# A change to a kernel

A Trainium2 kernel in raw Bass. Each change is traced through the code before it is run; then its result is given, and at the end why.

## The inputs

From the reference program:

~~~python
D_MODEL = 1024
BATCH = 1
SEQ = 128
DEPTH = 2
DEC_BATCH = 1
DEC_SEQ = 128
PAST_LEN = 128
GRID_W = 64
MA_HEADS = 4
MA_DK = 128
MA_DV = 128
MA_CHUNK = 64
NA_HEADS = 8
NA_DH = 64
NA_KR_MAX = 8
NA_KC = 16
NA_QB = 16
NA_KB = NA_QB + NA_KC
CTX_QBLOCK = 128
HG_HEADS = 4
HG_DK = 128
HG_DV = 128
HG_CHUNK = 32
BRANCH_W = 512
MA_W = MA_HEADS * MA_DK
NA_W = NA_HEADS * NA_DH
HG_W = HG_HEADS * HG_DK
N_GROUPS = 4
EXP_PER_GROUP = 4
N_EXPERTS = N_GROUPS * EXP_PER_GROUP
TOP_K_INNER = 2
D_EXPERT = 512
ROPE_BASE = 10000.0
LN_EPS = 1e-5
RMS_EPS = 1e-6
DEEPNORM_ALPHA = (2 * DEPTH) ** 0.25
DEEPNORM_BETA = (8 * DEPTH) ** -0.25
IN_SIZES = (MA_W, MA_W, MA_HEADS * MA_DV, MA_HEADS * MA_DV,
            MA_HEADS, MA_HEADS, MA_HEADS, MA_HEADS,
            NA_W, NA_W, NA_W,
            HG_W, HG_W, HG_W, HG_HEADS * HG_DV, HG_HEADS * HG_DV,
            D_MODEL, D_MODEL, D_MODEL)
N_IN = sum(IN_SIZES)
kernel_name = "hybrid_mlstm_natten_hgrn2_hmoe_diffusion_step"
~~~

The reference program's inputs, by name, type and shape:

~~~text
x_prompt: float32 [1, 128, 1024]
x_sample: float32 [1, 128, 1024]
c: float32 [1, 1024]
cache_na_k: float32 [1, 2, 8, 128, 64]
cache_na_v: float32 [1, 2, 8, 128, 64]
state_mlstm_C: float32 [1, 2, 2, 4, 128, 128]
state_mlstm_n: float32 [1, 2, 2, 4, 128]
state_mlstm_m: float32 [1, 2, 2, 4]
state_hgrn: float32 [1, 2, 2, 4, 128, 128]
c_ctx: float32 [1024]
w_mod: float32 [2, 1024, 6144]
b_mod: float32 [2, 6144]
w_in: float32 [2, 1024, 9232]
b_in: float32 [2, 9232]
mlstm_fbias: float32 [2, 2, 4]
hgrn_lb_logits: float32 [2, 2, 512]
na_rpb: float32 [2, 8, 15, 31]
w_branch: float32 [2, 3, 512, 1024]
w_out: float32 [2, 1024, 1024]
ln_g: float32 [2, 2, 1024]
ln_b: float32 [2, 2, 1024]
w_rg: float32 [2, 1024, 4]
w_re: float32 [2, 1024, 16]
w_e1: float32 [2, 16, 1024, 512]
w_e3: float32 [2, 16, 1024, 512]
w_e2: float32 [2, 16, 512, 1024]
~~~

## The kernel

This version passes the check below. Parts that the changes do not touch are left out, as marked.

~~~python
from contextlib import ExitStack
import numpy as np
import concourse.bass as bass
from concourse import mybir
F32 = mybir.dt.float32
U8 = mybir.dt.uint8
I32 = mybir.dt.int32
ALU = mybir.AluOpType
ACT = mybir.ActivationFunctionType
X = mybir.AxisListType.X
P = 128
D = 1024
DEPTH = 2
G = 2
KT = D // P
W = 512
HEADS = 4
# ... lines 18 to 20 left out
NE = 16
# ... lines 22 to 29 left out
RING = 3
SLOT = KT * W
N_MOD, N_IN, N_BR, N_OUT = 12, 18, 3, 2
MOD_SLOT = list(range(N_MOD))
IN_SLOT = [N_MOD + c for c in range(N_IN)]
FIRST_EXPERT_SLOT = N_MOD + N_IN + N_BR + N_OUT
SLOTS = FIRST_EXPERT_SLOT + 3 * NE
CAP = P // 2
PASSES = G * P // CAP
STEPS = PASSES * NE
assert N_IN % RING == 0
CF_F, CF_B, CQ, CI, AQ, AK, AV, AO, BQ, BK, BV, CG = range(12)
CHUNK_COL = [3600, 4112, 4624, 5136, 0, 512, 1024, 1536, 2064, 2576, 3088, 5648] + [6160 + W * j for j in range(6)]
GATES_COL = 2048
GATE_BUF = [CF_F, CF_B, CQ, CI, AQ, AK]
# ... lines 45 to 54 stand in the diff
def mod_row(vec, half_, g):
    return 2 * (2 * vec + half_) + g
def ring_order(l):
# ... lines 58 to 65 stand in the diff
AT = [{item: i for i, item in enumerate(order)} for order in RING_ORDER]
FIRST_EXPERT = [len(order) for order in RING_ORDER]
BASE = [sum(n + PASSES * 3 * NE for n in FIRST_EXPERT[:l]) for l in range(DEPTH)]
EMPTY = [sum(item[0] == "none" for item in order) for order in RING_ORDER]
def stream_slot(kind, l, i):
    at = {"mod": MOD_SLOT, "in": IN_SLOT}.get(kind, list(range(N_MOD + N_IN + (N_BR if kind == "out" else 0), SLOTS)))
    return l * SLOTS + at[i]
def fields(sizes):
    at, out = 0, {}
    for name, n in sizes:
# ... lines 76 to 86 stand in the diff
BIG_LDATA = LDATA["b_rows"][0]
H_ROUNDS = []
for _g in range(G):
    H_ROUNDS += [("prep", _g, 0), ("silu", _g, 0), ("turn", _g, 0)] + [("level", _g, i) for i in range(NL + 1)]
    H_ROUNDS += [("keys", _g, 0)] * (_g == 0) + [("out", _g, 0)]
H_ROUNDS += [("gate", 0, 0), ("gate", 1, 0)]
# ... lines 93 to 99 stand in the diff
    for _p in range(2):
        T_ROUNDS += [("na_scores", _g, _p), ("na_probs", _g, _p), ("na_out", _g, _p)]
NH, NT = len(H_ROUNDS), len(T_ROUNDS)
# ... lines 103 to 115 stand in the diff
    return {"prep": [(CQ, g)], "out": [(CI, g)], "gate": [(CG, g)]}.get(kind, [])
def t_needs(r):
    kind, g, _ = r
    return {"turn": [(AK, g)], "read_f": [(AV, g)], "gate": [(AO, g)], "na_turn": [(BK, g)], "na_out": [(BV, g)]}.get(kind, [])
# ... lines 120 to 126 stand in the diff
    ctx = ExitStack()
    with ctx:
        def sb(name, shape, dt=F32):
            return ctx.enter_context(nc.sbuf_tensor(name, shape, dt))
        def sem(name):
            return ctx.enter_context(nc.semaphore(name))
        ring = sb("ring", [P, RING, SLOT])
        bias_ring = sb("bias_ring", [P, RING, W])
        fullest = sb("fullest", [P, 1], I32)
        const = sb("const", [P, CONST_USED])
        ldata = sb("ldata", [P, N_LDATA])
# ... lines 138 to 143 stand in the diff
        rows = sb("rows", [P, DEPTH, W])
        row_mem = nc.dram_tensor("row_mem", (DEPTH, MROWS * W), F32, kind="Internal").ap()
        mod = sb("mod", [P, DEPTH, 4, MROWS])
        hbuf = sb("hbuf", [P, 13 * W])
        o_norm = sb("o_norm", [P, G, W])
# ... lines 149 to 151 left out
        K_F, Q_B, Q_F, K_B = range(4)
# ... lines 153 to 169 left out
        em = tbuf[:, 0:2 * W].rearrange("p (d n) -> p d n", d=2)
        dg = tbuf[:, 2 * W:4 * W].rearrange("p (d n) -> p d n", d=2)
        am = tbuf[:, 4 * W:5 * W]
        qTa = tbuf[:, 5 * W:6 * W]
        kTa = tbuf[:, 6 * W:7 * W]
        hs = tbuf[:, 7 * W:8 * W]
# ... lines 176 to 180 left out
        lb_e = chf[:, 20 * W:24 * W].rearrange("p (d j n) -> p d j n", d=2, j=DEPTH)
# ... lines 182 to 197 left out
        def small(*shape):
            n = int(np.prod(shape))
            a = small_at[0]
            small_at[0] += n
            v = sm[:, a:a + n]
            if len(shape) == 2:
                v = v.rearrange("p (a b) -> p a b", a=shape[0])
            if len(shape) == 3:
                v = v.rearrange("p (a b c) -> p a b c", a=shape[0], b=shape[1])
            return v
# ... lines 208 to 210 left out
        lf = small(2, G, 4)
        bc = small(2, G, 4)
        mx = small(2, G, 4)
        mt = small(2, G, 4)
        wi = small(2, G, 4)
# ... lines 216 to 221 stand in the diff
        n_mx = small(4)
        n_mb = small(4)
        n_sum = small(2, 4)
        bn6 = small(G, 2, 6)
        bn2 = small(G, 2)
# ... lines 227 to 234 left out
        psum = ctx.enter_context(nc.psum_tensor("psum", [P, 8, W], F32))
        PJ, EX, PP, T = 0, 2, 4, 6
# ... lines 237 to 240 left out
        def bank(b, n=1):
            return psum[:, b, :] if n == 1 else psum[:, b:b + n, :]
        def heads(ap):
            return ap.rearrange("p (h n) -> p h n", h=HEADS)
# ... lines 245 to 247 left out
        def totals(half):
            if half == 1:
                return f_T
            at = 9 * W + 2 * (W - 2 * W // half)
# ... lines 252 to 258 left out
        def over_cols(ap, n=P):
            return ap.unsqueeze(2).to_broadcast([P, 4, n])
        def c_(name):
            a, n = CONST[name]
            return const[:, a:a + n]
        def l_(name):
            a, n = LDATA[name]
            return ldata[:, a:a + n]
        ident = c_("ident")
        ones = c_("ones").to_broadcast([P, P])
# ... lines 269 to 272 left out
        C0 = l_("C0").rearrange("p (d h n) -> p d h n", d=2, h=HEADS)
        S0 = l_("S0").rearrange("p (d h n) -> p d h n", d=2, h=HEADS)
        sig = l_("b_rows")
        fold = c_("fold")
        rpb = l_("rpb").rearrange("p (a n) -> p a n", a=2)
# ... lines 278 to 286 stand in the diff
        slot_loaded = [sem(f"slot_loaded{i}") for i in range(RING)]
        bias_loaded = [sem(f"bias_loaded{i}") for i in range(RING)]
        slot_used = sem("slot_used")
        ln_loaded = sem("ln_loaded")
# ... lines 291 to 297 left out
        rows_added = sem("rows_added")
        cols_filled = sem("cols_filled")
        x_ready = sem("x_ready")
        xt_filled = sem("xt_filled")
        xt_read, xt_read_act = sem("xt_read"), sem("xt_read_act")
        mod_ready = sem("mod_ready")
# ... lines 304 to 307 left out
        proj_read = sem("proj_read")
# ... lines 309 to 312 left out
        t_pe, t_act, t_dve, t_pool = sem("t_pe"), sem("t_act"), sem("t_dve"), sem("t_pool")
# ... lines 314 to 362 left out
        class Chain:
            def __init__(self, eng, s, per, index=0):
                self.eng, self.s, self.per, self.index, self.n = eng, s, per, index, 0
            def __call__(self, ins, alone=None):
                self.n += 1
                ins.then_inc(self.s, 1)
                self.eng.wait_ge(self.s, self.index * self.per + self.n)
                if alone is not None:
                    self.eng.sem_inc(alone, 1)
            def close(self):
                assert self.n <= self.per, (self.s, self.n)
                if self.n < self.per:
                    self.eng.sem_inc(self.s, self.per - self.n)
        def proj(l, c, g):
# ... lines 377 to 383 stand in the diff
            return p * (3 * NE) + e * 3 + (BASE[l] + RING + FIRST_EXPERT[l] + j + 1)
        def arrived_e(l, p, e):
            return p * (NE * 16) + e * 16 + ((BASE[l] + FIRST_EXPERT[l]) // RING + 1) * 16
        def step(l, p, e):
            return l * STEPS + p * NE + (e + 1)
        def credit(eng, counts):
            for s, per in counts:
                eng.sem_inc(s, per)
# ... lines 392 to 425 left out
        def _(sp):
            def load(l, i):
# ... lines 428 to 430 left out
                if kind == "none":
                    sp.sem_inc(slot_loaded[j], 16)
                else:
                    sp.dma_start(ring[:, j, :], dram["stream"][stream_slot(kind, item_l, n)]).then_inc(slot_loaded[j], 16)
            def load_early(i):
                m = (EARLY_MOD[0] + EARLY_MOD[1])[i]
                sp.dma_start(early_slot[i], dram["stream"][stream_slot("mod", 0, m)]).then_inc(early_loaded[i], 16)
            def norm_and_gates(l, sub):
                r = mod_row(GATE[sub], 0, 0)
                sp.dma_start(lnb, dram["ln"][l * 2 + sub]).then_inc(ln_loaded, 16)
                sp.wait_ge(rows_stored, l * 16 + 16)
                sp.dma_start(gate_b.rearrange("p a n -> p (a n)"),
                             row_mem[l, r * W:(r + 2 * G) * W].unsqueeze(0).to_broadcast([P, 2 * G * W])).then_inc(ln_loaded, 16)
# ... lines 444 to 456 stand in the diff
                    load(l, i)
                    if kind == "in":
                        sp.wait_ge(proj_read, l * (2 * N_IN) + (2 * c + 2))
                        sp.dma_start(bias_ring[:, c % RING, :], dram["b_in"][l * N_IN + c]).then_inc(bias_loaded[c % RING], 16)
                    if (kind, c, l) == ("in", 0, 0):
# ... lines 462 to 467 stand in the diff
                    if (kind, c, l) == ("in", 0, 1):
                        sp.wait_ge(ldata_free, l + 1)
                        layer_data(l)
                        bounds_data()
                    if (kind, c) == ("branch", 0):
                        sp.wait_ge(h_dve, l * NH + NH)
                        sp.wait_ge(h_act, l * NH + NH)
                        sp.wait_ge(h_pool, l * NH + NH)
                        sp.wait_ge(state_stored, l * N_STATE + N_STATE)
                        norm_and_gates(l, 0)
                sp.wait_ge(x_ready, l * 4 + 4)
# ... lines 479 to 499 left out
        def _(pe):
# ... lines 501 to 503 left out
            def slot(l, *item):
                i = AT[l][item]
                pe.wait_ge(slot_loaded[i % RING], arrived(l, i))
                return ring[:, i % RING, :].rearrange("p (k n) -> p k n", k=KT)
# ... lines 508 to 511 left out
            def turn_x(l, sub, g, at):
                pe.wait_ge(x_ready, l * 4 + (2 * sub + g + 1))
                for b in range(2):
                    turn(at + b, x[:, g, b * W:(b + 1) * W]).then_inc(xt_filled, 1)
            def x_turned(l, sub, g):
                pe.wait_ge(xt_read, l * 4 + (2 * sub + g + 1))
                pe.wait_ge(xt_read_act, l * 4 + (2 * sub + g + 1))
            def mod_products(w, m, b, start, stop):
                for k in range(KT):
                    j = k % 4
                    mm = pe.matmul(psum[MROWS * j:MROWS * (j + 1), b, :], scZ[:, k, ZC - 2 * m:ZC - 2 * m + MROWS], w[:, k, :],
                                   start=(start and k < 4), stop=(stop and k >= 4))
                return mm
            def early_mod(part):
                for i in range(2):
                    n = 2 * part + i
# ... lines 528 to 534 stand in the diff
                for k in range(KT):
                    j = k % 4
                    mm = pe.matmul(psum[MROWS * j:MROWS * (j + 1), b, 0:G * P], w[:, k, :], hT[:, k, :], start=(k < 4), stop=(k >= 4))
                return mm
            def narrow_tokens(n, b, at):
                for g in range(G):
                    mm = pe.matmul(psum[:, b, at + g * n:at + (g + 1) * n], parts[:, g * P:(g + 1) * P], fold[:, 0:n], start=True, stop=True)
                return mm
# ... lines 543 to 549 stand in the diff
                def h_round(n):
                    kind, g, i = H_ROUNDS[n]
                    if n:
                        pe.wait_ge(h_act, l * NH + n)
                        pe.wait_ge(h_dve, l * NH + n)
                        pe.wait_ge(h_pool, l * NH + n)
                    if kind in ("prep", "silu", "gate"):
                        pe.sem_inc(h_pe, 1)
                    if kind == "turn":
                        turn(EX, ch[:, g, CQ, :])
                        turn(EX + 1, ch[:, g, CF_F, :])
                        turn(PP, ch[:, g, CF_B, :]).then_inc(h_pe, 1)
                    if kind == "level":
                        for h in range(HEADS):
                            hp = slice(h * P, (h + 1) * P)
# ... lines 565 to 570 left out
                    if kind == "out":
                        pe.wait_ge(proj_read, proj(l, CI, g))
                        if g == 0:
                            for d in range(2):
                                for h in range(HEADS):
                                    hp = slice(h * P, (h + 1) * P)
                                    pe.matmul(psum[:, EX + d, hp], k_tok[:, d, hp], ch[:, g, CI, hp], start=True, stop=True)
                        for h in range(HEADS):
                            hp = slice(h * P, (h + 1) * P)
# ... lines 580 to 584 left out
                def t_round(n):
# ... lines 586 to 593 left out
                    tiles = [slice(h * P, (h + 1) * P) for h in range(HEADS)]
# ... lines 595 to 602 left out
                    if kind in ("max", "decay"):
                        for d in range(2):
                            mm = pe.matmul(bank(T + d), ones, dg[:, d, :], start=True, stop=True)
                    if kind == "turn":
                        turn(T, ch[:, g, AQ, :])
                        mm = turn(T + 1, ch[:, g, AK, :])
# ... lines 609 to 634 stand in the diff
                    if kind == "na_turn":
                        turn(T, ch[:, g, BQ, :])
                        mm = turn(T + 1, ch[:, g, BK, :])
                    if kind == "na_cache":
                        mm = turn(T, l_("ck"))
# ... lines 640 to 674 left out
                def before_first_chunk(q):
                    g, part = q // 2, q % 2
                    if l == 0:
                        if part == 0:
                            pe.wait_ge(xt_read, g + 1)
# ... lines 680 to 686 stand in the diff
                for q in ([0, 2, 1, 3] if l == 0 else [0, 1, 2, 3]) + list(range(4, QUARTERS)):
                    c, g, part = q // 4, (q // 2) % 2, q % 2
# ... lines 689 to 720 stand in the diff
                    w = slot(l, "branch", l, b).rearrange("p k n -> p (k n)").rearrange("p (k n) -> p k n", k=BT)
# ... lines 722 to 728 stand in the diff
                        for hf in range(2):
                            if b:
                                pe.wait_ge(br_added, l * 12 + (4 * (b - 1) + 2 * g + hf + 1))
                            for k in range(BT):
                                mm = pe.matmul(bank(BR_BANK[g] + hf), brT[:, b % 2, k, g * P:(g + 1) * P],
                                               w[:, k, hf * W:(hf + 1) * W], start=(k == 0), stop=(k == BT - 1))
                            mm.then_inc(slot_used if (g, hf) == (1, 1) else br_filled, 1)
# ... lines 736 to 756 left out
                def hold_clock(n):
                    for _ in range(n):
                        pe.matmul(bank(5), ident, const[:, 0:W], start=True, stop=True)
# ... lines 760 to 847 left out
                    return n_fullest
                def no_pass():
                    pe.wait_ge(slot_used, used_e(l, 1, 0, -1))
                    pe.sem_inc(slot_used, (PASSES - 1) * 3 * NE)
# ... lines 852 to 858 stand in the diff
            credit(act, ACT_STEP)
            act.preload_act_table_set("natural_log_exp_and_others")
# ... lines 861 to 867 stand in the diff
                    ins = act.activation(hT[:, 4 + j, g * P:(g + 1) * P], psum[:, at + 1, j * P:(j + 1) * P], ACT.Identity,
                                         scale=scale, bias=shift)
                ins.then_inc(xt_read_act, 1)
# ... lines 871 to 878 stand in the diff
                    if kind == "prep":
                        act.wait_ge(proj_read, proj(l, CQ, g))
                        act.activation(hsig, ch[:, g, CF_F:CQ + 1, :].rearrange("p c n -> p (c n)"), ACT.Exp, scale=-1.0)\
# ... lines 882 to 884 left out
                        act.activation(hsig, hsig, ACT.Exp, scale=-1.0).then_inc(h_exp, 1)
                        act.sem_inc(h_act, 1)
                    elif kind == "silu":
                        act.sem_inc(h_act, 1)
                    elif kind == "turn":
                        act.activation(f_T, bank(EX + 1, 2), ACT.Copy).then_inc(h_forget, 1)
                        act.activation(qk[:, K_F::3, :], bank(EX + 1, 2), ACT.Copy, scale=-1.0, bias=1.0).then_inc(h_act, 1)
# ... lines 892 to 916 left out
                def t_round(n):
# ... lines 918 to 926 left out
                    elif kind == "decay":
                        act.wait_ge(t_half, half(l, n))
                        act.wait_ge(t_pool, l * NT + n)
                        for d in range(2):
                            for h in range(HEADS):
                                hp = slice(h * P, (h + 1) * P)
# ... lines 933 to 1065 left out
        @block.vector
        def _(dve):
            tt, ts, stt = dve.tensor_tensor, dve.tensor_scalar, dve.scalar_tensor_tensor
            dve.sem_inc(ldata_free, 1)
# ... lines 1070 to 1076 stand in the diff
            dve.wait_ge(dve_tick, 2)
            dve.reciprocal(mod_scratch, mod_scratch).then_inc(dve_tick, 1)
            dve.wait_ge(dve_tick, 3)
            tt(scZ[:, :, ZC:ZC + G], scT[:, :, :], mod_scratch, ALU.mult).then_inc(silu_c, 1)
# ... lines 1081 to 1100 stand in the diff
                        dve.wait_ge(early_filled, part + 1)
                        if part:
                            dve.wait_ge(rows_added, part)
# ... lines 1104 to 1112 stand in the diff
                    link(ts(c_("iota"), c_("iota"), 1.0, None, ALU.add))
                    dve.wait_ge(x_loaded, 16)
                def h_round(n):
                    kind, g, i = H_ROUNDS[n]
                    dve.wait_ge(h_pe, l * NH + (n + 1))
                    if kind == "prep":
                        dve.wait_ge(h_exp, l * (3 * G) + (2 * g + 1))
                        ts(hsig, hsig, 1.0, LN_MAX, ALU.add, ALU.min).then_inc(h_plus, 1)
                        dve.sem_inc(h_dve, 1)
# ... lines 1122 to 1133 left out
                    elif kind == "level":
                        if i == 0:
                            tt(heads(att), heads(bank(PP)), over_heads(ident), ALU.mult).then_inc(h_dve, 1)
                        else:
                            ins = widen(dve, slice(Q_F, K_B + 1), 1 << (i - 1), 1)
# ... lines 1139 to 1157 left out
                def t_round(n):
# ... lines 1159 to 1179 left out
                    elif kind == "max":
# ... lines 1181 to 1183 left out
                        tt(mx[:, :, g, :], mx[:, :, g, :], m0[:, :, g, :], ALU.max).then_inc(t_dve, 1)
                    elif kind == "decay":
                        for d in range(2):
                            ins = tt(heads(em[:, d, :]), over_heads(mask[1 - d]), heads(bank(T + d)), ALU.subtract)
                            if g == 0:
                                last = (P - 1) * (1 - d)
                                ins = tt(ws[:, d, :], ig[:, d, g, :], heads(bank(T + d))[:, :, last], ALU.subtract)
                        ins.then_inc(t_half, 1)
                        dve.wait_ge(t_act, l * NT + (n + 1))
                        dve.sem_inc(t_dve, 1)
                    elif kind == "turn":
                        dve.tensor_copy(qTa, bank(T)).then_inc(t_dve, 1)
                    elif kind == "scores":
# ... lines 1197 to 1223 stand in the diff
                        dve.wait_ge(t_back, l * 3 + (g + 2))
                        ts(am, am, 1.0, LN_MAX, ALU.add, ALU.min).then_inc(t_half, 1)
                        dve.wait_ge(t_act, l * NT + (n + 1))
                        tt(ch[:, g, AO, :], am, hs, ALU.mult).then_inc(t_dve, 1)
                    elif kind == "na_turn":
                        dve.tensor_copy(na_kT, bank(T + 1)).then_inc(t_dve, 1)
                    elif kind == "na_cache":
                        dve.tensor_copy(na_cT, bank(T)).then_inc(t_dve, 1)
                    elif kind == "na_scores":
# ... lines 1233 to 1248 left out
                        dve.reciprocal(n_sum[:, 0, :], n_sum[:, 0, :]).then_inc(t_dve, 1)
                    elif kind == "na_probs":
                        dve.tensor_copy(na_pT[:, 0, :], bank(T)).then_inc(t_dve, 1)
                    elif kind == "na_out":
                        o = ch[:, g, BQ, :].rearrange("p (j a n) -> p j a n", j=4, a=2)[:, :, i, :]
                        tt(o, psum[:, T, 0:4 * NAD].rearrange("p (j n) -> p j n", j=4), over_cols(n_sum[:, 0, :], NAD), ALU.mult)\
                            .then_inc(t_dve, 1)
                    else:
# ... lines 1257 to 1264 stand in the diff
                    if q % 2:
                        if g:
                            dve.wait_ge(slot_used, used(l, AT[l]["in", l, c]))
# ... lines 1268 to 1283 stand in the diff
                    for g in range(G):
                        for hf in range(2):
                            n = 2 * g + hf
                            if n == 3:
                                dve.wait_ge(slot_used, used(l, AT[l]["branch", l, b]))
# ... lines 1289 to 1344 left out
                sums = psum[:, T, 0:3 * NE].rearrange("p (a n) -> p a n", a=3)
# ... lines 1346 to 1364 left out
                def pick(n, e):
                    for g in range(G):
                        ins = ts(e_pick[:, g, :], c_("iota"), rank[:, g, bass.ds(e, 1)], None, ALU.is_equal)
                    ins.then_inc(pick_ready, 1)
                def select(n, e):
                    for g in range(G):
                        ins = ts(e_sel[:, g, :].rearrange("p (a n) -> p a n", a=2), c_("iota").unsqueeze(1).to_broadcast([P, 2, CAP]),
# ... lines 1372 to 1377 left out
                def silu(n):
# ... lines 1379 to 1429 left out
                link.close()
        @block.gpsimd
        def _(pool):
            tt = pool.tensor_tensor
# ... lines 1434 to 1440 stand in the diff
                    if kind == "turn":
                        pool.wait_ge(h_act, l * NH + (n + 1))
                        tt(k_sum, qk[:, K_F, :], qk[:, K_B, :], ALU.add).then_inc(h_pool, 1)
                    elif kind == "level" and i:
# ... lines 1445 to 1447 left out
                        ins = widen(pool, slice(K_F, Q_B + 1), half_, 0)
                        if i < NL:
                            ins.then_inc(h_widened, 1)
                            pairs = totals(half_).rearrange("p d (m s) -> p d m s", s=2)
                            ins = tt(totals(2 * half_), pairs[:, :, :, 0], pairs[:, :, :, 1], ALU.mult)
# ... lines 1453 to 1455 left out
                def diagonal(v, g):
                    for d in range(2):
                        ins = tt(heads(dg[:, d, :]), over_heads(ident), over_cols(v[:, d, g, :]), ALU.mult)
                    return ins
                def t_round(n):
# ... lines 1461 to 1471 left out
                    elif kind == "decay" and g == 1:
                        pool.wait_ge(proj_read, proj(l, AK, 1))
                        halves_ = lambda v: v.rearrange("p (h a b n) -> p h a b n", h=4, a=2, b=2)
                        sin = c_("sin").rearrange("p (a b n) -> p a b n", a=2, b=2)
                        for c in (AQ, AK):
                            v = ch[:, 1, c, :]
                            tt(heads(am), heads(v), over_heads(c_("cos")), ALU.mult)
                            for b in range(2):
                                ins = tt(halves_(hs)[:, :, :, b, :], halves_(v)[:, :, :, 1 - b, :],
                                         sin[:, :, b, :].unsqueeze(1).to_broadcast([P, 4, 2, 32]), ALU.mult)
                            link(ins)
                            ins = tt(v, am, hs, ALU.add)
# ... lines 1484 to 1486 left out
                    elif kind == "read_b" and g == 0:
                        pool.sem_inc(pool_tick, 1)
                        link(pool.tensor_scalar(ws, ws, QSCALE, None, ALU.mult))
                        for d in range(2):
                            ins = tt(heads(dg[:, d, :]), heads(ch[:, 0, AK, :]), over_cols(ws[:, d, :]), ALU.mult)
# ... lines 1492 to 1494 left out
                def lower_bounds():
                    assert DEPTH == 2
                    pool.wait_ge(lb_top, l + 1)
                    for j in range(DEPTH):
                        ins = tt(lb_e[:, :, j, :], lb_e[:, :, j, :], lb_m, ALU.subtract)
# ... lines 1500 to 1544 left out
    cos, sin = np.zeros((P, 2, 2, quarter), np.float32), np.zeros((P, 2, 2, quarter), np.float32)
# ... lines 1546 to 1575 left out
    ldata = np.zeros((DEPTH, P, N_LDATA), np.float32)
# ... lines 1577 to 1621 left out
    const = constants()
# ... lines 1623 to 1636 left out
    dram = {k[3:]: nc.dram_tensor(k, a.shape, mybir.dt.from_np(a.dtype), kind="ExternalInput").ap() for k, a in arrays.items()}
# ... lines 1638 to 1643 left out
~~~

## The check

Each version is built for the chip and then run in the instruction-level simulator with its race detector on. The run must end, and the outputs must be finite and agree with the reference within bounds. A version can fail by a data race, a semaphore race, a deadlock, NaN or inf, wrong values, a read of memory that it has not written, or a refusal by the build. The simulator fills memory that was never written with NaN and refuses most reads of bytes that still belong to an earlier tile.

## Change 1, to the kernel above

~~~diff
--- before.py
+++ after.py
@@ -45,10 +45,9 @@
 LEVELS = [64, 32, 16, 8, 4, 2, 1]
 NL = len(LEVELS)
 EARLY_MOD = [[0, 2], [1, 3]]
-MODS_AFTER = {c: [(0, 3 + c)] for c in range(1, 9)}
-for _m in range(N_MOD):
-    MODS_AFTER.setdefault(5 + _m, []).append((1, _m))
-MOD_ADDS = [(0, m) for m in EARLY_MOD] + [(l, [m]) for c in sorted(MODS_AFTER) for l, m in MODS_AFTER[c]]
+MODS_AFTER = [dict(zip([2, 3, 5, 6, 7, 9, 10, 11, 13, 14, 15, 16], [(0, m) for m in range(4, N_MOD)] + [(1, m) for m in range(4)])),
+              dict(zip([2, 4, 6, 8, 10, 12, 14, 16], [(1, m) for m in range(4, N_MOD)]))]
+MOD_ADDS = [(0, m) for m in EARLY_MOD] + [(l, [m]) for after in MODS_AFTER for l, m in after.values()]
 MROWS = 32
 ZC = 2 * (N_MOD - 1)
 SHIFT, SCALE, GATE = (0, 3), (1, 4), (2, 5)
@@ -58,8 +57,8 @@
     order = []
     for c in range(N_IN):
         order.append(("in", l, c))
-        if l == 0:
-            order += [("mod",) + m for m in MODS_AFTER.get(c, [])]
+        if c in MODS_AFTER[l]:
+            order.append(("mod",) + MODS_AFTER[l][c])
     order += [("branch", l, b) for b in range(N_BR)] + [("out", l, hf) for hf in range(N_OUT)]
     return [("none", l, i) for i in range(-len(order) % RING)] + order
 RING_ORDER = [ring_order(l) for l in range(DEPTH)]
@@ -76,11 +75,11 @@
         out[name] = (at, n)
         at += n
     return out, at
-CONST, N_CONST = fields([("ident", P), ("tri_f", P), ("tri_b", P), ("rest_f", P), ("rest_b", P),
+CONST, N_CONST = fields([("ident", P), ("fold", MROWS), ("tri_f", P), ("tri_b", P), ("rest_f", P), ("rest_b", P),
                          ("below", P), ("above", P),
-                         ("cos", P), ("sin", P), ("iota", CAP), ("fold", MROWS), ("ones", 1), ("first", 4),
+                         ("cos", P), ("sin", P), ("iota", CAP), ("ones", 1), ("first", 4),
                          ("level_mask", NL * P // 4), ("level_f", NL * P), ("level_b", NL * P)])
-CONST_USED = CONST["level_f"][0]
+CONST_EARLY, CONST_USED = CONST["tri_f"][0], CONST["level_f"][0]
 LDATA, N_LDATA = fields([("C0", 2 * W), ("S0", 2 * W), ("rpb", 2 * W), ("ck", W), ("cv", W), ("w_gates", KT * MROWS),
                          ("w_route", KT * MROWS), ("b_gates", 16), ("fbias", 8), ("n0", 8), ("m0", 16),
                          ("past", DEPTH), ("b_rows", W)])
@@ -93,7 +92,7 @@
 T_ROUNDS = [("gates", 0, 0), ("forget", 0, 0), ("cumsum", 0, 0)]
 for _g in range(G):
     T_ROUNDS += [("max", _g, 0), ("decay", _g, 0), ("turn", _g, 0), ("scores", _g, 0), ("read_f", _g, 0), ("read_b", _g, 0)]
-    T_ROUNDS += [("state", 0, 0), ("norm_state", 0, 0)] if _g == 0 else [("inter_b", 1, 0)]
+    T_ROUNDS += [("state", 0, 0), ("norm_state", 0, 0)] if _g == 0 else [("inter", 1, 0)]
     T_ROUNDS += [("gate", _g, 0)]
 for _g in range(G):
     T_ROUNDS += [("na_turn", _g, 0)] + [("na_cache", _g, 0)] * (_g == 1)
@@ -103,13 +102,13 @@
 QUARTERS = 4 * N_IN
 def ready_quarter(chunk, g):
     return 4 * chunk + 2 * g + 2
-SPARE = {"prep": 2, "silu": 1, "state": 1, "norm_state": 2}
+SPARE = {"prep": 2, "silu": 1, "state": 1, "norm_state": 2, "cumsum": 1, "max": 1, ("decay", 1): 1, "na_scores": 1}
 def plan(rounds, first, needs):
     at, q = [], first
     for r in rounds:
         q = max([q] + [ready_quarter(c, g) for c, g in needs(r)])
         at.append(q)
-        q += 1 + SPARE.get(r[0], 0)
+        q += 1 + SPARE.get(r[:2], SPARE.get(r[0], 0))
     return at
 def h_needs(r):
     kind, g, _ = r
@@ -120,7 +119,7 @@
 TURN_AT = QUARTERS - 4
 LB_AT = 8
 H_AT = plan(H_ROUNDS, 0, h_needs)
-T_AT = plan(T_ROUNDS, 3, t_needs)
+T_AT = plan(T_ROUNDS, 6, t_needs)
 assert max(H_AT + T_AT) < TURN_AT and T_AT[0] <= LB_AT < H_AT[0]
 assert all(ready_quarter(12 + j, 0) - 1 > (H_AT[-3] if j < 4 else T_AT[T_ROUNDS.index(("gate", 1, 0))]) for j in range(6))
 def build(nc, dram, out):
@@ -138,6 +137,7 @@
         x = sb("x", [P, G, D])
         hT = sb("hT", [P, KT, G * P])
         ch = sb("ch", [P, G, 12, W])
+        values = sb("values", [P, G, HEADS, P + 1])
         lb = sb("lb", [P, 2, W])
         scT = sb("scT", [P, KT, G])
         scZ = sb("scZ", [P, KT, ZC + MROWS])
@@ -216,6 +216,7 @@
         ex = small(2, G, 4)
         dn = small(2, 4)
         rr = small(2, 4)
+        qn = small(2, 4)
         ws = small(2, 4)
         h4 = small(4)
         h4b = small(4)
@@ -278,9 +279,12 @@
         w_gates = l_("w_gates").rearrange("p (k n) -> p k n", k=KT)
         w_route = l_("w_route").rearrange("p (k n) -> p k n", k=KT)
         m0 = l_("m0").rearrange("p (d g h) -> p d g h", d=2, g=G)
-        c_loaded, const_loaded, x_loaded = sem("c_loaded"), sem("const_loaded"), sem("x_loaded")
+        c_loaded, x_loaded = sem("c_loaded"), sem("x_loaded")
+        ident_loaded, const_loaded, rows_zero = sem("ident_loaded"), sem("const_loaded"), sem("rows_zero")
         early_loaded = [sem(f"early_loaded{i}") for i in range(4)]
         early_filled = sem("early_filled")
+        lb_loaded = sem("lb_loaded")
+        xt_first = sem("xt_first")
         ldata_loaded = sem("ldata_loaded")
         b_rows_loaded = sem("b_rows_loaded")
         ldata_free = sem("ldata_free")
@@ -377,7 +381,8 @@
             return l * (2 * N_IN) + (2 * RING + 2 * c + g + 1)
         def added(l, m):
             return MOD_ADDS.index((l, [m])) + 1
-        ALL_ADDED = len(MOD_ADDS)
+        def all_added(l):
+            return 2 + sum(len(after) for after in MODS_AFTER[:l + 1])
         def used(l, i):
             return BASE[l] + (RING + i + 1)
         def used_e(l, p, e, j):
@@ -444,13 +449,14 @@
             def layer_data(l):
                 sp.dma_start(ldata[:, :BIG_LDATA], dram["ldata"][l, :, :BIG_LDATA]).then_inc(ldata_loaded, 16)
             def bounds_data():
-                sp.dma_start(lb_e, dram["lb_logits"]).then_inc(ldata_loaded, 16)
+                sp.dma_start(lb_e, dram["lb_logits"]).then_inc(lb_loaded, 16)
             sp.dma_start(scT[:, :, :], dram["c_cols"]).then_inc(c_loaded, 16)
             load_early(0)
+            sp.dma_start(const[:, :CONST_EARLY], dram["const"][:, :CONST_EARLY]).then_inc(ident_loaded, 16)
+            sp.wait_ge(rows_zero, 1)
             for l in range(DEPTH):
-                sp.dma_start(rows[:, l, :], dram["ldata"][l, :, BIG_LDATA:]).then_inc(b_rows_loaded, 16)
+                sp.dma_start(rows[0:MROWS, l, :], dram["ldata"][l, 0:MROWS, BIG_LDATA:]).then_inc(b_rows_loaded, 16)
             load_early(1)
-            sp.dma_start(const[:, :], dram["const"][:, :CONST_USED]).then_inc(const_loaded, 16)
             sp.dma_start(x[:, :, :], dram["x"]).then_inc(x_loaded, 16)
             for l in range(DEPTH):
                 for i, (kind, _, c) in enumerate(RING_ORDER[l]):
@@ -462,6 +468,7 @@
                         load_early(2)
                         load_early(3)
                     if (kind, c, l) == ("in", 1, 0):
+                        sp.dma_start(const[:, CONST_EARLY:], dram["const"][:, CONST_EARLY:CONST_USED]).then_inc(const_loaded, 16)
                         layer_data(l)
                         sp.wait_ge(early_filled, 2)
                         bounds_data()
@@ -528,7 +535,7 @@
                     pe.wait_ge(early_loaded[n], 16)
                     mm = mod_products(early_slot[n].rearrange("p (k n) -> p k n", k=KT), EARLY_MOD[part][i], T, i == 0, i == 1)
                 mm.then_inc(early_filled, 1)
-                pe.wait_ge(const_loaded, 16)
+                pe.wait_ge(ident_loaded, 16)
                 pe.wait_ge(rows_added, part + 1)
                 mod_columns([0], T + 1).then_inc(cols_filled, 1)
             def narrow(w, b):
@@ -543,7 +550,8 @@
             def mod_columns(layers, b):
                 for l in layers:
                     for j in range(4):
-                        mm = pe.matmul(psum[:, b, (4 * l + j) * MROWS:(4 * l + j + 1) * MROWS], rows[:, l, j * P:(j + 1) * P], fold,
+                        at = 4 * (l - layers[0]) + j
+                        mm = pe.matmul(psum[:, b, at * MROWS:(at + 1) * MROWS], rows[:, l, j * P:(j + 1) * P], fold,
                                        start=True, stop=True)
                 return mm
             for l in range(DEPTH):
@@ -609,26 +617,22 @@
                     if kind == "scores":
                         for hp in tiles:
                             mm = pe.matmul(psum[:, T, hp], kTa[:, hp], qTa[:, hp], start=True, stop=True)
-                    if kind == "read_f":
-                        for j in range(8):
-                            pe.matmul(psum[:, T + 1, j:j + 1], em[:, j // 4, tiles[j % 4]], c_("ones"), start=True, stop=True)
-                            if g == 1:
-                                pe.matmul(psum[:, T + 1, 8 + j:9 + j], qTa[:, tiles[j % 4]], l_("n0")[:, j:j + 1], start=True, stop=True)
-                        for hp in tiles:
-                            mm = pe.matmul(psum[:, T, hp], em[:, 0, hp], ch[:, g, AV, hp], start=True, stop=True)
-                    if kind == "read_b":
+                    if kind in ("read_f", "read_b"):
+                        d = 0 if kind == "read_f" else 1
+                        if (d, g) == (0, 1):
+                            for h, hp in enumerate(tiles):
+                                pe.matmul(psum[:, T + 1, 304 + 2 * h:306 + 2 * h], qTa[:, hp], l_("n0")[:, h::HEADS], start=True, stop=True)
                         for h, hp in enumerate(tiles):
-                            mm = pe.matmul(psum[:, T, hp], em[:, 1, hp], ch[:, g, AV, hp], start=True, stop=True)
-                        if g == 1:
+                            mm = pe.matmul(psum[:, T + h // 2, (h % 2) * (P + 1):(h % 2 + 1) * (P + 1)], em[:, d, hp], values[:, g, h, :],
+                                           start=True, stop=True)
+                    if kind == "inter":
+                        for d in range(2):
                             for h, hp in enumerate(tiles):
-                                mm = pe.matmul(psum[:, T + 1, hp], qTa[:, hp], C0[:, 0, h, :], start=True, stop=True)
-                    if kind == "inter_b":
-                        for h, hp in enumerate(tiles):
-                            mm = pe.matmul(psum[:, T, hp], qTa[:, hp], C0[:, 1, h, :], start=True, stop=True)
+                                mm = pe.matmul(psum[:, T + d, hp], qTa[:, hp], C0[:, d, h, :], start=True, stop=True)
                     if kind == "state":
                         for d in range(2):
-                            for hp in tiles:
-                                mm = pe.matmul(psum[:, T + d, hp], dg[:, d, hp], ch[:, 0, AV, hp], start=True, stop=True)
+                            for h, hp in enumerate(tiles):
+                                mm = pe.matmul(psum[:, T + d, hp], dg[:, d, hp], values[:, 0, h, 0:P], start=True, stop=True)
                     if kind == "norm_state":
                         for d in range(2):
                             mm = pe.matmul(psum[0:1, T + d, :], c_("ones"), dg[:, d, :], start=True, stop=True)
@@ -680,7 +684,7 @@
                         else:
                             if g == 0:
                                 early_mod(1)
-                            pe.wait_ge(xt_read_act, g + 1)
+                            pe.wait_ge((xt_read_act, xt_first)[g], 1)
                     elif part == 0:
                         turn_x(l, 0, g, 2 + 2 * g)
                         x_turned(l, 0, g)
@@ -689,32 +693,31 @@
                     if c == 0:
                         before_first_chunk(q)
                     if q == T_AT[0]:
-                        pe.wait_ge(ldata_loaded, l * 32 + 32)
+                        pe.wait_ge(const_loaded, 16)
+                        pe.wait_ge(ldata_loaded, l * 16 + 16)
                     in_order(h_round, t_round, q)
                     if q == TURN_AT:
                         pe.wait_ge(h_dve, l * NH + NH)
                         pe.wait_ge(t_dve, l * NT + NT)
                         turn_branch(0)
                         turn_branch(1)
-                        pe.wait_ge(rows_added, ALL_ADDED)
+                        pe.wait_ge(rows_added, all_added(l))
                         pe.matmul(psum[0:MROWS, EX, :], fold, rows[:, l, :], start=True, stop=True).then_inc(rows_summed, 1)
-                        if l == 0:
-                            mod_columns(range(DEPTH), EX + 1).then_inc(cols_filled, 1)
+                        mod_columns(range(l, DEPTH), EX + 1).then_inc(cols_filled, 1)
                     w = slot(l, "in", l, c)
                     if part == 0 and c:
                         pe.wait_ge(proj_read, proj(l, c - 1, g))
-                        if l == 0 and g < len(MODS_AFTER.get(c - 1, [])):
-                            lm, m = MODS_AFTER[c - 1][g]
-                            pe.wait_ge(rows_added, added(lm, m))
+                        if g == 0 and c - 1 in MODS_AFTER[l]:
+                            pe.wait_ge(rows_added, added(*MODS_AFTER[l][c - 1]))
                     for k in range(4 * part, 4 * part + 4):
                         mm = pe.matmul(bank(PJ + g), hT[:, k, g * P:(g + 1) * P], w[:, k, :], start=(k == 0), stop=(k == KT - 1))
                     if part:
                         mm.then_inc(slot_used if g else proj_filled, 1)
-                    if l == 0 and q % 4 == 3:
-                        for i, (lm, m) in enumerate(MODS_AFTER.get(c, [])):
-                            w = slot(l, "mod", lm, m)
-                            pe.wait_ge(proj_read, proj(l, c, i))
-                            mod_products(w, m, PJ + i, True, True).then_inc(slot_used, 1)
+                    if q % 4 == 3 and c in MODS_AFTER[l]:
+                        lm, m = MODS_AFTER[l][c]
+                        w = slot(l, "mod", lm, m)
+                        pe.wait_ge(proj_read, proj(l, c, 0))
+                        mod_products(w, m, PJ, True, True).then_inc(slot_used, 1)
                 pe.wait_ge(br_ready, l * 3 + 1)
                 turn_branch(2)
                 for b in range(N_BR):
@@ -722,7 +725,7 @@
                     pe.wait_ge(br_ready, l * 3 + (b + 1))
                     if b == 0:
                         pe.wait_ge(rows_copied, l + 1)
-                        pe.wait_ge(mod_ready, 2)
+                        pe.wait_ge(mod_ready, l + 2)
                     for g in range(G):
                         if (b, g) == (0, 1):
                             pe.wait_ge(proj_read, proj(l, N_IN - 1, 1))
@@ -852,7 +855,7 @@
                     skip(pe, l, PE_STEP)
                 further_passes(pe, expert_pass(0), expert_pass, no_pass)
                 if l + 1 < DEPTH:
-                    hold_clock(9)
+                    hold_clock(7)
                 pe.wait_ge(spread_added, step(l, PASSES, 0) * 4)
         @block.scalar
         def _(act):
@@ -861,7 +864,7 @@
             act.wait_ge(c_loaded, 16)
             act.activation(mod_scratch, scT[:, :, :], ACT.Exp, scale=-1.0).then_inc(exp_c, 1)
             def modulate(l, sub, g, at):
-                act.wait_ge(mod_ready, 1 + (l + sub > 0))
+                act.wait_ge(mod_ready, l + sub + 1)
                 act.wait_ge(xt_filled, l * 8 + (4 * sub + 2 * g + 2))
                 for j in range(4):
                     scale, shift = (mod[:, l, j, r:r + 1] for r in (mod_row(SCALE[sub], 1, g), mod_row(SHIFT[sub], 1, g)))
@@ -871,8 +874,8 @@
             for l in range(DEPTH):
                 link = Chain(act, act_chain, 64, l)
                 if l == 0:
-                    for g in range(G):
-                        modulate(l, 0, g, 2 + 2 * g)
+                    modulate(l, 0, 0, 2)
+                    act.sem_inc(xt_read_act, 1)
                 def h_round(n):
                     kind, g, i = H_ROUNDS[n]
                     act.wait_ge(h_pe, l * NH + (n + 1))
@@ -1070,7 +1073,9 @@
             dve.sem_inc(x_ready, G)
             dve.sem_inc(proj_read, 2 * RING)
             credit(dve, DVE_STEP)
+            dve.memset(rows[:, :, :], 0.0).then_inc(rows_zero, 1)
             dve.wait_ge(c_loaded, 16)
+            dve.memset(values[:, :, :, P], 1.0)
             dve.memset(scZ[:, :, :], 0.0).then_inc(dve_tick, 1)
             dve.wait_ge(exp_c, 1)
             ts(mod_scratch, mod_scratch, 1.0, None, ALU.add).then_inc(dve_tick, 1)
@@ -1081,20 +1086,21 @@
             for l in range(DEPTH):
                 link = Chain(dve, dve_chain, 300, l)
                 def columns(b, layers, plus_one):
-                    link(dve.tensor_copy(mod[:, 0:layers, :, :],
-                                         psum[:, b, 0:4 * layers * MROWS].rearrange("p (l j r) -> p l j r", l=layers, j=4)))
+                    n = len(layers)
+                    link(dve.tensor_copy(mod[:, layers[0]:layers[0] + n, :, :],
+                                         psum[:, b, 0:4 * n * MROWS].rearrange("p (l j r) -> p l j r", l=n, j=4)))
                     for i, (lm, sub) in enumerate(plus_one):
                         r = mod_row(SCALE[sub], 0, 0)
                         ins = ts(mod[:, lm, :, r:r + 4], mod[:, lm, :, r:r + 4], 1.0, None, ALU.add)
                         if i < len(plus_one) - 1:
                             link(ins)
                     return ins
-                def modulate(l, sub, g, at):
-                    dve.wait_ge(xt_filled, l * 8 + (4 * sub + 2 * g + 1))
+                def modulate(l, sub, g, at, b=0):
+                    dve.wait_ge(xt_filled, l * 8 + (4 * sub + 2 * g + b + 1))
                     for j in range(4):
-                        scale, shift = (mod[:, l, j, r:r + 1] for r in (mod_row(SCALE[sub], 0, g), mod_row(SHIFT[sub], 0, g)))
-                        ins = ts(hT[:, j, g * P:(g + 1) * P], psum[:, at, j * P:(j + 1) * P], scale, shift, ALU.mult, ALU.add)
-                    ins.then_inc(xt_read, 1)
+                        scale, shift = (mod[:, l, j, r:r + 1] for r in (mod_row(SCALE[sub], b, g), mod_row(SHIFT[sub], b, g)))
+                        ins = ts(hT[:, 4 * b + j, g * P:(g + 1) * P], psum[:, at + b, j * P:(j + 1) * P], scale, shift, ALU.mult, ALU.add)
+                    ins.then_inc(xt_first if b else xt_read, 1)
                 if l == 0:
                     dve.wait_ge(b_rows_loaded, DEPTH * 16)
                     for part in range(2):
@@ -1104,9 +1110,10 @@
                         tt(rows[:, 0, :], rows[:, 0, :], bank(T), ALU.add).then_inc(rows_added, 1)
                         dve.wait_ge(cols_filled, part + 1)
                         if part:
-                            link(columns(T + 1, 1, [(0, 0)]), mod_ready)
+                            link(columns(T + 1, [0], [(0, 0)]), mod_ready)
+                            modulate(l, 0, 1, 4, b=1)
                         else:
-                            link(columns(T + 1, 1, [(0, 0)]))
+                            link(columns(T + 1, [0], [(0, 0)]))
                             for g in range(G):
                                 modulate(l, 0, g, 2 + 2 * g)
                     dve.wait_ge(const_loaded, 16)
@@ -1197,27 +1204,34 @@
                         for d in range(2):
                             ins = tt(em[:, d, :], em[:, d, :], bank(T), ALU.mult)
                         ins.then_inc(t_dve, 1)
-                    elif kind == "read_f":
-                        den = psum[:, T + 1, 0:8].rearrange("p (d h) -> p d h", d=2)
+                    elif kind in ("read_f", "read_b"):
+                        d = 0 if kind == "read_f" else 1
+                        sums = psum[:, T:T + 2, 0:2 * (P + 1)].rearrange("p b (h n) -> p b h n", h=2)
+                        pairs = lambda v: v.rearrange("p (b h) -> p b h", b=2)
+                        if (d, g) == (0, 1):
+                            q_n = psum[:, T + 1, 304:304 + 2 * HEADS].rearrange("p (h d) -> p d h", d=2)
+                            link(tt(qn, q_n, wi[:, :, g, :], ALU.mult))
                         if g == 0:
-                            link(dve.tensor_copy(dn, den))
+                            link(dve.tensor_copy(pairs(dn[:, d, :]), sums[:, :, :, P]))
                         else:
-                            q_n = psum[:, T + 1, 8:16].rearrange("p (d h) -> p d h", d=2)
-                            link(tt(dn, q_n, wi[:, :, g, :], ALU.mult))
-                            link(tt(dn, den, dn, ALU.add))
-                        link(ts(rr, dn, -1.0, None, ALU.mult))
-                        link(tt(dn, dn, rr, ALU.max))
-                        link(tt(dn, dn, ex[:, :, g, :], ALU.max))
-                        link(dve.reciprocal(rr, dn))
+                            link(tt(pairs(dn[:, d, :]), sums[:, :, :, P], pairs(qn[:, d, :]), ALU.add))
+                        link(ts(rr[:, d, :], dn[:, d, :], -1.0, None, ALU.mult))
+                        link(tt(dn[:, d, :], dn[:, d, :], rr[:, d, :], ALU.max))
+                        link(tt(dn[:, d, :], dn[:, d, :], ex[:, d, g, :], ALU.max))
+                        link(dve.reciprocal(rr[:, d, :], dn[:, d, :]))
                         if g == 1:
-                            link(tt(wi[:, :, g, :], wi[:, :, g, :], rr, ALU.mult))
-                        tt(heads(hs), heads(bank(T)), over_cols(rr[:, 0, :]), ALU.mult).then_inc(t_dve, 1)
-                    elif kind in ("read_b", "inter_b"):
-                        terms = [(T, rr[:, 1, :])] + [(T + 1, wi[:, 0, 1, :])] * g if kind == "read_b" else [(T, wi[:, 1, 1, :])]
-                        for j, (b, s) in enumerate(terms):
-                            link(tt(heads(am), heads(bank(b)), over_cols(s), ALU.mult))
+                            link(tt(wi[:, d, g, :], wi[:, d, g, :], rr[:, d, :], ALU.mult))
+                        o = (hs, am)[d].rearrange("p (b h n) -> p b h n", b=2, h=2)
+                        ins = tt(o, sums[:, :, :, 0:P], pairs(rr[:, d, :]).unsqueeze(3).to_broadcast([P, 2, 2, P]), ALU.mult)
+                        if d:
+                            link(ins)
                             ins = tt(hs, hs, am, ALU.add)
-                            if j < len(terms) - 1:
+                        ins.then_inc(t_dve, 1)
+                    elif kind == "inter":
+                        for d in range(2):
+                            link(tt(heads(am), heads(bank(T + d)), over_cols(wi[:, d, 1, :]), ALU.mult))
+                            ins = tt(hs, hs, am, ALU.add)
+                            if d == 0:
                                 link(ins)
                         ins.then_inc(t_dve, 1)
                     elif kind == "gate":
@@ -1257,8 +1271,9 @@
                         dve.sem_inc(t_dve, 1)
                 for q in range(QUARTERS):
                     if q == T_AT[0]:
-                        dve.wait_ge(ldata_loaded, l * 32 + 32)
+                        dve.wait_ge(ldata_loaded, l * 16 + 16)
                     if q == LB_AT:
+                        dve.wait_ge(lb_loaded, l * 16 + 16)
                         tt(lb_m, lb_e[:, :, 0, :], lb_e[:, :, 1, :], ALU.max).then_inc(lb_top, 1)
                     in_order(h_round, t_round, q)
                     c, g = q // 4, (q // 2) % 2
@@ -1268,16 +1283,19 @@
                         else:
                             dve.wait_ge(proj_filled, l * N_IN + (c + 1))
                             dve.wait_ge(bias_loaded[c % RING], l * (N_IN // RING * 16) + (c // RING + 1) * 16)
-                        tt(ch[:, g, c if c < 12 else GATE_BUF[c - 12], :], bank(PJ + g), bias_ring[:, c % RING, :], ALU.add)\
-                            .then_inc(proj_read, 1)
-                        if g and l == 0:
-                            for i, (lm, m) in enumerate(MODS_AFTER.get(c, [])):
-                                dve.wait_ge(slot_used, used(l, AT[l]["mod", lm, m]))
-                                dve.wait_ge(rows_added, added(lm, m) - 1)
-                                tt(rows[:, lm, :], rows[:, lm, :], bank(PJ + i), ALU.add).then_inc(rows_added, 1)
-                    if l == 0 and q == TURN_AT:
-                        dve.wait_ge(cols_filled, 3)
-                        link(columns(EX + 1, DEPTH, [(0, 1)] + [(lm, sub) for lm in range(1, DEPTH) for sub in range(2)]), mod_ready)
+                        if c == AV:
+                            ins = tt(values[:, g, :, 0:P], heads(bank(PJ + g)), heads(bias_ring[:, c % RING, :]), ALU.add)
+                        else:
+                            ins = tt(ch[:, g, c if c < 12 else GATE_BUF[c - 12], :], bank(PJ + g), bias_ring[:, c % RING, :], ALU.add)
+                        ins.then_inc(proj_read, 1)
+                        if g and c in MODS_AFTER[l]:
+                            lm, m = MODS_AFTER[l][c]
+                            dve.wait_ge(slot_used, used(l, AT[l]["mod", lm, m]))
+                            dve.wait_ge(rows_added, added(lm, m) - 1)
+                            tt(rows[:, lm, :], rows[:, lm, :], bank(PJ), ALU.add).then_inc(rows_added, 1)
+                    if q == TURN_AT:
+                        dve.wait_ge(cols_filled, 3 + l)
+                        link(columns(EX + 1, range(l, DEPTH), [(lm, lm == l) for lm in range(l, DEPTH)]), mod_ready)
                 dve.wait_ge(gates_ready, l + 1)
                 dve.wait_ge(rows_stored, l * 16 + 16)
                 for b in range(3):
@@ -1434,7 +1452,7 @@
             pool.wait_ge(const_loaded, 16)
             for l in range(DEPTH):
                 link = Chain(pool, pool_chain, 64, l)
-                pool.wait_ge(ldata_loaded, l * 32 + 32)
+                pool.wait_ge(ldata_loaded, l * 16 + 16)
                 def h_round(n):
                     kind, g, i = H_ROUNDS[n]
                     pool.wait_ge(h_pe, l * NH + (n + 1))
~~~

### Trace

1. Diff in order.
   - `MODS_AFTER` becomes one dict per layer, at most one mod per chunk. `MOD_ADDS` and `ring_order` follow it.
   - `fold` moves beside `ident`. `CONST_EARLY` splits the const load.
   - `inter_b` becomes `inter`; `SPARE`, `plan` and T start 6 change.
   - New buffers: `values` [P,2,4,129] and `qn`.
   - New semaphores: `ident_loaded`, `rows_zero`, `lb_loaded`, `xt_first`.
   - SP: `rows` is loaded on 32 partitions after a DVE memset; the rest of const loads at ("in",1,0).
   - PE: `mod_columns` indexing, read rounds on banks T and T+1, mods only in bank PJ, TURN_AT work in both layers, `mod_ready` at l+2, `hold_clock` 7.
   - ACT: only g=0 is modulated early, followed by a bare `sem_inc(xt_read_act, 1)`.
   - DVE: `modulate` takes `b`, reads are split per direction, the AV chunk goes to `values`.
   - Pool: ldata count 16 per layer.

2. Ring. Layer 0 has 18+12+3+2=35 items and 1 empty; layer 1 has 18+8+5=31 and 2 empties. That gives 36 and 33, both multiples of 3, as `arrived_e` needs. `MOD_ADDS` holds 2+12+8=22, so `all_added` is 14 then 22. The chunk-16 add in DVE q=67 precedes PE's wait at q=68. The counts agree.

3. Is PJ overwritten too soon? PE waits `proj_read, proj(l, c, 0)` before the mod. The next chunk's g=0 waits `rows_added, added(*MODS_AFTER[l][c - 1])`. First trip c=2, middle c=9 and last c=16 are all covered (c=17 waits for 16). Closed.

4. Const. SP reaches ("in",1,0) with the proj_read credit of 6 against 2 and 4, and ring index 2 within the first three slots. No printed wait blocks the late DMA, so DVE's `const_loaded` wait is met. PE waits for it at q=6, before the t rounds. `ident` and `fold` have `ident_loaded`. Closed.

5. `rows`: `dve.memset(rows...).then_inc(rows_zero, 1)` precedes SP's wait, and DVE then waits `b_rows_loaded` 32. Partitions 32 to 127 hold zeros. Whether the host put data there is in left-out lines.

6. Plan. T starts at 6: cumsum 8, max0 10, decay0 12, turn0 22, read_f0 26, state 28, norm_state 30, gate0 33, max1 34, decay1 36, inter 42, gate1 43. The last na_out is at 62, below 68. T_AT[0]=6 ≤ 8 < 10. For j=4 the last assert gives 65 > 43. Closed.

7. Read rounds. Head h writes bank T+h//2 at columns (h%2)*129 to +129, at most 258. `q_n` sits at 304 to 312, clear of these. The strided `n0[:, h::HEADS]` gives d=0,1 per head, and `"p (h d) -> p d h"` undoes it. Each matmul is a single start/stop group; by the Trainium skill's PSUM page a start clears bits and not data, so earlier columns survive. The ones column is written by DVE before `scZ`'s tick, and 0:P by the AV add before `proj_read`. `read_b` reuses both banks only after the previous round's DVE increment. `wi` is scaled for each d before `inter`. Closed. The size of `sm` for 8 more floats is not printed.

8. `mod_ready`: 1 after early part 1, 2 at TURN_AT of layer 0, 3 at TURN_AT of layer 1. ACT's l+sub+1 gives 1, 2, 2, 3, and PE waits for 2 and 3. `plus_one` is (0,1),(1,0), then (1,1), and each later modulate finds its scale raised once. `cols_filled` 3+l matches 2 early plus one per layer. Closed.

9. `xt_first`: DVE does `modulate(l, 0, 1, 4, b=1)`, reading bank 5 after xt_filled 0+2+1+1=4 and after the linked column update. It increments `xt_first`, and PE's q=3 waits on it. Closed.

10. `ldata_loaded`: layer data alone is now 16 per layer and the three waits match. `lb_e` has its own semaphore, and DVE waits for it at q=8. Closed on the printed lines.

11. `xt_read_act`. ACT runs
    `modulate(l, 0, 0, 2)`, whose last activation does `ins.then_inc(xt_read_act, 1)`, and then directly
    `act.sem_inc(xt_read_act, 1)`.
    PE at q=1 waits `xt_read_act` ≥ 1. Before, two activations supplied 1 and 2 in engine order, and each wait needed its own.
    Can the bare increment arrive first? The activations wait for `mod_ready` and `xt_filled`, and then are dispatched to the engine. `sem_inc` has no operand and no wait of its own. The Trainium skill's PSUM page states that a sequencer-only semaphore op waits only for earlier instructions to be dispatched, not to complete, and that such an increment is no completion signal.
    So value 1 can come from the bare increment while the fourth activation is still writing `hT[:, 7, 0:128]`, and PE would read it at k=7.

12. Does the kernel's other code order such pairs? `Chain` puts `wait_ge(self.s, ...)` between `then_inc` and `sem_inc(alone, 1)`. `no_pass` waits on `slot_used` before its bulk increment. The prep round's activation increments `h_exp`, a different semaphore from the bare `h_act`, and the previous round's `h_act` is already forced through `h_pe`. Here no wait stands between the two increments of one semaphore. The totals (4 per layer) still agree, so no hang follows; the threshold 1 is what is ambiguous.

13. Forecast. Counts, banks and plan hold; the unseen points are the `sm` size and the host's `b_rows` layout. The one fault met is step 11: a wait that two unordered increments can satisfy. It lies at the start of layer 0, ahead of everything else, with a possible race on `hT` as its consequence. The likeliest first report is a semaphore race on `xt_read_act`, unless the simulator orders a bare increment behind the activation.

Verdict before the run: it fails with a semaphore race (chance of passing: 36 in 100).

### Result

The version failed with a semaphore race.

~~~text
SemaphoreRace: PE (I-617) waits for semaphore $135 xt_read_act >= 1, which can be met by Activation (I-3891) (incremented it to 1) and also by Activation (I-3892) (incremented it to 2): on hardware the wait may pass after either.
~~~

## Trying a fix

Step 11 found this fault: I-3891 is the last activation of `modulate(l, 0, 0, 2)`, I-3892 is the bare `act.sem_inc(xt_read_act, 1)`, and PE's q=1 wait for 1 accepts either. The bare increment needs a wait for the first, as in `Chain`.

~~~diff
--- before.py
+++ after.py
@@ -876,4 +876,5 @@
                 if l == 0:
                     modulate(l, 0, 0, 2)
+                    act.wait_ge(xt_read_act, 1)
                     act.sem_inc(xt_read_act, 1)
                 def h_round(n):
~~~

The activation alone can now supply the 1, and the bare increment comes after it, so PE's wait has one meaning. ACT waits only for its own earlier instruction, so no cycle arises, and the total stays 4 per layer. The printed `mod_ready`, `xt_first` and `lb_loaded` counts show no like slip. What remains is a fault the first one hid, likely in left-out lines: a race on reused buffers or a wrong value. Chance of passing: 82 in 100.

The patched version passed the check.

The pass confirms that, with PE's wait kept at 1, the bare increment needed an order behind the activation. The check found no further fault hidden behind the first. The patch cures the fault, though it was not run on a chip. PE's wait for g=0 could have been raised to 2 instead, since 2 needs both increments; that was not tried.

## Why change 1 failed

An increment that a wait did not count is safe when it is ordered after the wait, or after the increments that the wait counted; here the bare one was neither. Before the change no bare increment stood here: each count came from an activation's completion, in engine order.

By the Trainium skill's PSUM page the fault may also be real on a chip (not run): PE could read `hT` at k=7 before the last activation finishes.

The trace in hindsight. The forecast was right. Steps 11 and 12 decided it, and both hold: the first reached the exact wait and the two increments, the second that no wait stands between them. Steps 4, 5 and 7 rested partly on left-out lines: the ring load's own waits, the host's `b_rows` layout, the size of `sm` and the opening of PE's t_round. The patched version changes none of these, so its pass settles these doubts for the check. The result also settles the closing condition in step 13: the checker does not take the bare increment as ordered behind the activation.

To carry over. When a change replaces an instruction's completion increment with a bare `sem_inc` to keep a total, list every increment that can reach each threshold, and look for a wait between the bare one and the engine instruction in front of it. Without one, the bare increment is still safe if it is ordered after the wait on that threshold in some other way, or if the threshold needs both increments.
